# A change to a kernel

A Trainium2 kernel in raw Bass. Each change is traced through the code before it is run; then its result is given, and at the end why.

## The inputs

From the reference program:

~~~python
D_MODEL = 1024
BATCH = 1
SEQ = 2048
DEPTH = 1
DEC_BATCH = 8
DEC_SEQ = 8
PAST_LEN = 16384
PAGE_SIZE = 128
N_MEM = 256
MIX_WIDTH = 2 * D_MODEL
ML_WIDTH = D_MODEL
ML_HEADS = 4
ML_HEAD_DIM = ML_WIDTH // ML_HEADS
CONV_CH = D_MODEL // 2
CONV_K = 3
XA_WIDTH = D_MODEL // 2
XA_HEADS = 4
XA_HEAD_DIM = XA_WIDTH // XA_HEADS
CHUNK = 64
EPS = 1e-6
IN_SIZES = [ML_WIDTH] * 5 + [ML_HEADS, ML_HEADS] + [CONV_CH] * 4 + [XA_WIDTH] * 2
IN_COLS = sum(IN_SIZES)
kernel_name = "hybrid_mlstm_shortconv_memxattn_step"
_drawn_inputs = setup_inputs
def setup_inputs(seed: int = 0) -> dict:
    key = jax.random.key(seed)
    ks = jax.random.split(key, 20)
    nrm = jax.random.normal
    f32 = jnp.float32
    x_prompt = nrm(ks[0], (BATCH, SEQ, D_MODEL), f32)
    x_sample = nrm(ks[1], (DEC_BATCH, DEC_SEQ, D_MODEL), f32)
    state_mlstm_C = 0.05 * nrm(ks[2], (DEPTH, DEC_BATCH, ML_HEADS, ML_HEAD_DIM, ML_HEAD_DIM), f32)
    state_mlstm_n = 0.5 * nrm(ks[3], (DEPTH, DEC_BATCH, ML_HEADS, ML_HEAD_DIM), f32)
    state_mlstm_m = jax.random.uniform(ks[4], (DEPTH, DEC_BATCH, ML_HEADS), f32, 0.0, 4.0)
    state_conv = 0.5 * nrm(ks[5], (DEPTH, DEC_BATCH, CONV_K - 1, CONV_CH), f32)
    cache_mem_k = nrm(ks[6], (DEPTH, DEC_BATCH, N_MEM, XA_HEADS, XA_HEAD_DIM), f32)
    cache_mem_v = nrm(ks[7], (DEPTH, DEC_BATCH, N_MEM, XA_HEADS, XA_HEAD_DIM), f32)
    mem_prompt = nrm(ks[8], (BATCH, N_MEM, D_MODEL), f32)
    g_norm = 1.0 + 0.05 * nrm(ks[9], (DEPTH, D_MODEL), f32)
    w_in = nrm(ks[10], (DEPTH, D_MODEL, IN_COLS), f32) * D_MODEL ** -0.5
    forget_bias = jnp.tile(jnp.linspace(3.0, 6.0, ML_HEADS, dtype=f32), (DEPTH, 1))
    b_if = jnp.concatenate([0.1 * nrm(ks[11], (DEPTH, ML_HEADS), f32),
                            forget_bias + 0.1 * nrm(ks[12], (DEPTH, ML_HEADS), f32)], axis=-1)
    g_head = 1.0 + 0.05 * nrm(ks[13], (DEPTH, ML_WIDTH), f32)
    conv_w = nrm(ks[14], (DEPTH, CONV_K, CONV_CH), f32) * CONV_K ** -0.5
    conv_b = 0.02 * nrm(ks[15], (DEPTH, CONV_CH), f32)
    g_mem = 1.0 + 0.05 * nrm(ks[16], (DEPTH, D_MODEL), f32)
    w_mem_kv = nrm(ks[17], (DEPTH, D_MODEL, 2 * XA_WIDTH), f32) * D_MODEL ** -0.5
    w_out = nrm(ks[18], (DEPTH, MIX_WIDTH, D_MODEL), f32) * MIX_WIDTH ** -0.5
    g_final = 1.0 + 0.05 * nrm(ks[19], (D_MODEL,), f32)
    return {"x_prompt": x_prompt, "x_sample": x_sample,
            "state_mlstm_C": state_mlstm_C, "state_mlstm_n": state_mlstm_n,
            "state_mlstm_m": state_mlstm_m, "state_conv": state_conv,
            "cache_mem_k": cache_mem_k, "cache_mem_v": cache_mem_v,
            "mem_prompt": mem_prompt,
            "g_norm": g_norm, "w_in": w_in, "b_if": b_if, "g_head": g_head,
            "conv_w": conv_w, "conv_b": conv_b, "g_mem": g_mem, "w_mem_kv": w_mem_kv,
            "w_out": w_out, "g_final": g_final}
def setup_inputs(seed=0):
    import zlib
    import numpy as np
    out = dict(_drawn_inputs(seed))
    spreads = {}
    factors = {'g_head': 2.912, 'conv_b': 8.0, 'cache_mem_k': 3.737, 'cache_mem_v': 2.917}
    for name, (base, spread) in spreads.items():
        noise = np.random.default_rng([zlib.crc32(name.encode()), seed]).standard_normal(out[name].shape)
        drawn = base * np.exp(spread * noise) if base else spread * noise
        out[name] = __import__('jax').numpy.asarray(drawn.astype(out[name].dtype))
    for name, factor in factors.items():
        out[name] = (out[name] * factor).astype(out[name].dtype)
    return out
~~~

## The kernel

This version passes the check below. Parts that the changes do not touch are left out, as marked.

~~~python
from contextlib import ExitStack
import concourse.bass as bass
from concourse import mybir
F32 = mybir.dt.float32
F32R = mybir.dt.float32r
ALU = mybir.AluOpType
ACT = mybir.ActivationFunctionType
AX = mybir.AxisListType
P = 128
D = 1024
KD = D // P
T = 2048
DB, DT = 8, 8
TS = DB * DT
TT = T + TS
NT = T // P
# ... lines 17 to 21 left out
EPS = 1e-6
# ... lines 23 to 27 left out
KM = 8
SQ = 32
# ... lines 30 to 41 left out
def layer(nc, x_prompt, x_sample, st_C, st_n, st_m, st_conv, mem_k, mem_v, mem_prompt,
          g_norm, w_in, b_if, g_head, conv_w, conv_b, g_mem, w_mem_kv, w_out, g_final,
          y_prompt, y_sample, C_prompt, n_prompt, m_prompt, conv_prompt, mk_prompt, mv_prompt,
          C_sample, n_sample, m_sample, conv_sample):
    ctx = ExitStack()
    with ctx:
        S, X, M = (Semaphores(nc, stage) for stage in ("proj", "attend", "recur"))
        ctx.enter_context(nc.allow_non_contiguous_dma(reason="small states and gates change their layout"))
        def dram(name, shape):
            return nc.dram_tensor(name, shape, F32, kind="Internal").ap()
        def sb(c, name, shape, dt=F32, side="left"):
# ... lines 53 to 59 stand in the diff
            mkT=dram("scr_mkT", (P, H, NM)),
            wc=dram("scr_wc", (H * NT + H * DB,)))
        bank = [ctx.enter_context(nc.psum_tensor(f"bank{i}", [P, 512], F32)) for i in range(8)]
        ident = sb(ctx, "ident", [P, P])
        columns = gate_columns(lambda *a: sb(ctx, *a))
        def overlay(at, name, shape, dt=F32):
            with ExitStack() as c:
                if at:
                    sb(c, "to_" + name, [P, at // 4])
                return sb(c, name, shape, dt)
        last_y = overlay(0, "last_y", [P, 2, KM, P], F32R)
        raw = sb(ctx, "raw", [P, KD, 512])
# ... lines 72 to 78 stand in the diff
        with ExitStack() as c01:
            wstage = sb(c01, "wstage", [P, D])
            spare = sb(c01, "spare", [P, 640])
            xh = sb(c01, "xh", [P, 7, 4, HALF], F32R)
            with ExitStack() as c:
                sb(c, "xl_front", [P, 28 * HALF - (SLOTS + 2) * D])
                rows = sb(c, "rows", [P, SLOTS, D])
                gm, junk = sb(c, "gm", [P, D]), sb(c, "junk", [P, D])
            xl = sb(c01, "xl", [P, 7, 4, HALF], F32R)
            with ExitStack() as c:
                project(nc, block, S, X, lambda *a: sb(c, *a), bank, ident, w, xf, convw, wstage, xh, xl, rows, gm, junk, raw, work, yh, yl,
# ... lines 90 to 96 left out
        wmh, wml = sb(ctx, "wm_h", [P, KM, D], F32R), sb(ctx, "wm_l", [P, KM, D], F32R)
        late_w = tuple(overlay(4 * 4 * D * i, name, [P, 4, D], F32R) for i, name in enumerate(("x_wx_h", "x_wx_l")))
        res = overlay(46080, "x_res", [P, 2, D])
# ... lines 100 to 110 left out
def tile_rows(ap, t):
    return ap[t * P:(t + 1) * P, :]
# ... lines 113 to 115 left out
PASS = 2 * HALF
# ... lines 117 to 124 left out
    at = a - PASS * s
    out = []
    for half in range(2):
# ... lines 128 to 155 left out
    at = FIRST_COLUMN[kind] + 2 * P * i
# ... lines 157 to 210 left out
def project(nc, block, S, X, sb, bank, ident, w, xf, convw, wstage, xh, xl, rows, gmem, junk, raw, work, yh, yl, columns, x_prompt, x_sample,
# ... lines 212 to 244 left out
    gi, gf, gF, gt, gz, gw = (sb(n, [R96, P]) for n in ("gi", "gf", "gF", "gt", "gz", "gw"))
# ... lines 246 to 249 left out
    yc = work[:, PASS + 2:2 * PASS + 2]
    th = (work[:, 0:PASS], work[:, PASS + 2:2 * PASS + 2])
# ... lines 252 to 266 left out
    def backs(u, kh):
        src = bank[2 * (u % 2) + kh].ap().rearrange("p (k n) -> p k n", k=4)
# ... lines 269 to 287 left out
        s, at = q // UNITS_A_PASS, place(q) - after
        return at // EVERY if s < PASSES - 1 and at >= 0 and at % EVERY == 0 and at // EVERY < 6 else None
    def dest(q, n):
        s, kind, i = JOBS[q]
        c = slice(PASS * s, PASS * (s + 1))
        to, at = {"qk": (w["qk"], 2 * i), "z": (w["z"], 2 * i),
                  "qx": (w["xa"], 2 * i), "zx": (w["xa"], 4 + 2 * i), "cv": (w["yc"], i)}[kind]
        return to[at + n, :, c]
    def store_squares(sp, q, n, sem):
# ... lines 297 to 299 left out
        to = w["vob"][("v", "o", "qk").index(kind), PASS // SQ * s:PASS // SQ * s + groups]
# ... lines 301 to 316 left out
    def _(sp):
        def load_rows(u):
            wait(sp, S["x_turned"], u - SLOTS + 1)
            src = mem_prompt[0, u * P:(u + 1) * P, :] if u < 2 else x_rows(x_prompt, x_sample, 0, u - 2)
            sp.dma_start(rows[:row_count(u), u % SLOTS, :], src).then_inc(S[f"rows_loaded{u % SLOTS}"], 16)
# ... lines 322 to 342 left out
        for half in range(2):
            sp.dma_start(bif[64 * half:64 * half + 8, :], b_if[0].rearrange("(a b) -> a b", b=1)).then_inc(S["bif_loaded"], 16)
        def load(q):
# ... lines 346 to 351 left out
            for cols, src in pair_weights(w_in, *JOBS[q][1:]):
                sp.dma_start(wraw[:, r % 2, :, cols], src).then_inc(S[f"raw_loaded{r % 2}"], 16)
        def store(q):
            if q < 0:
                return
            if JOBS[q][1] == "gate":
                s = JOBS[q][0]
                sp.wait_ge(S["gate_evacuated"], s + 1)
                for j in range(4):
                    at = PASS * s + HALF * (j // 2)
                    sp.dma_start(w["gate"][8 * (j % 2):8 * (j % 2) + 8, at:at + HALF],
                                 gst[32 * j:32 * j + 8, :]).then_inc(S["gate_out"], 16)
                return
            kind, p = JOBS[q][1], CN.pair[q] % 2
            for n in stored_rows(kind)[::-1]:
                if kind in ("z", "zx"):
                    sp.wait_ge(S["post"], CN.posted[q][0] + 2 - n)
                elif kind == "cv":
                    sp.wait_ge(S["post"], CN.posted[q][0] + 1)
                else:
                    sp.wait_ge(S["out_dve"], 3 * CN.pair[q] + (2 if n else 3))
                    if n:
                        sp.wait_ge(S["out_pool"], CN.pair[q] + 1)
                if kind in ("v", "o"):
                    store_squares(sp, q, n, S[f"stored{p}{n}"])
                else:
                    sp.dma_start(dest(q, n), stage[:, p, n, :]).then_inc(S["late_stored"] if q == N - 1 else S[f"stored{p}{n}"], 16)
                if kind == "qk" and JOBS[q][2] >= 4:
                    store_squares(sp, q, n, S[f"stored{p}{n}"])
# ... lines 381 to 395 left out
        def gate_chain(q):
# ... lines 397 to 424 left out
            if at in tables:
# ... lines 426 to 435 left out
                if name == "a":
                    sp.dma_start(w["wc"].rearrange("(r a) -> r a", a=1), gf[:, P - 1:P]).then_inc(S["wc_stored"], 16)
# ... lines 438 to 445 left out
        def conv_weight(q):
            k = (q - G - 1) // 6
            if q > G and (q - G) % 6 == 1 and k < 4:
                wait(sp, S["wc_low"], k)
                sp.dma_start(wstage[:, :], w_out[0, (KM + k) * P:(KM + k + 1) * P, :]).then_inc(S["wstage_loaded"], 16)
        def next_stage(q):
            if q == N - 2:
                sp.wait_ge(S["post"], CN.posts)
                sources = (w["mkT"], w["xa"][0:H, :, 0:P].rearrange("f p t -> p f t"), w["yc"][:, :, 0:P].rearrange("f p t -> p f t"))
                for (a, b), src in zip(WORK_PARTS, sources):
                    sp.dma_start(work[:, a:b].rearrange("p (h t) -> p h t", h=4), src).then_inc(X["first_inputs"], 16)
# ... lines 457 to 485 left out
    def _(pool):
        pool.memset(eps[:, :], EPS).then_inc(S["eps_ready"], 1)
        pool.memset(ident[:, :], 0.0).then_inc(S["ident_zero"], 1)
# ... lines 489 to 510 left out
        def add(q):
            if JOBS[q][1] == "gate":
                return
            r = CN.pair[q]
            pool.wait_ge(S["snap"], 4 * r + 4)
            before_write(pool, q, 1)
            pool.tensor_tensor(outputs(q)[1][1], snap[:, 3, :], snap[:, 1, :], ALU.add).then_inc(S["out_pool"], 1)
# ... lines 518 to 534 left out
        def sums(q):
# ... lines 536 to 538 left out
            done = sum(len(pieces(x + 1, i)) for x in range(s + 1) for i in range(6))
# ... lines 540 to 556 left out
    def _(pe):
# ... lines 558 to 617 left out
        done = [0]
# ... lines 619 to 688 left out
    def _(act):
# ... lines 690 to 727 left out
        def tanh(q, n):
# ... lines 729 to 733 left out
            dst = thc[:, :] if kind == "cv" else th[n]
# ... lines 735 to 788 left out
        def squares(q):
# ... lines 790 to 797 left out
            done = turned_before(s, i)
            wait(act, S["x_back0"], done)
            wait(act, S["x_back1"], done)
            for half in range(2):
                act.activation(bank[6 + half][:n, :], xin[:n, 512 * half:512 * (half + 1)], ACT.Square,
                               accum_out=ss[:n, i, half:half + 1]).then_inc(S["x_squared"], 1)
        def back(q):
# ... lines 805 to 811 left out
            src = bank[6].ap().rearrange("p (k n) -> p k n", k=4)
            for half, to, n, at in pieces(s + 1, i):
                act.activation(xf[:, HOME[half, 0], :, to:to + n], src[:, :, at:at + n], ACT.Copy).then_inc(S["x_back0"], 1)
        def square_rows(u):
# ... lines 816 to 818 left out
            act.activation(junk[:n, :], rows[:n, u % SLOTS, :], ACT.Square, accum_out=ss1[:n, c]).then_inc(S["rows_squared"], 1)
            act.wait_ge(S["rows_squared"], u + 1)
            act.activation(sd1[:n, c], ss1[:n, c], ACT.Sqrt, scale=1.0 / D, bias=eps[:n, :]).then_inc(S["std_ready"], 1)
        def rows_back(u):
            act.wait_ge(S["x_turned"], u + 1)
            for dst, src in backs(u, 0):
                act.activation(dst, src, ACT.Copy).then_inc(S["back0"], 1)
# ... lines 826 to 847 left out
        def memory_out(q, i):
# ... lines 849 to 856 left out
            if q == 0 and i in (3, 5):
                act.wait_ge(S["kv_copied"], 4)
                for n in (i - 3, i - 2):
                    st, kv = n // 2, n % 2
                    dst = (mk_prompt, mv_prompt)[kv][0, 0].rearrange("s h d -> s (h d)")[st * P:(st + 1) * P, :]
                    act.dma_start(dst, kvs[:, n, :]).then_inc(S["kv_stored"], 16)
# ... lines 863 to 869 left out
        def next_stage(q, i):
            if q != N - 1:
                return
            if i == 1:
                act.wait_ge(X["first_inputs"], 48)
                act.activation(yh[:, 0:4, :], yc0, ACT.Copy).then_inc(X["cv_high"], 1)
            if i == 4:
                act.wait_ge(X["nb_ready"], 1)
                act.wait_ge(S["wc_low"], 4)
                for g in range(4):
                    act.activation(pr0[:, g, :], bank[g // 2][:, (g % 2) * NM:(g % 2 + 1) * NM], ACT.Exp,
                                   bias=nb0[:, g:g + 1], scale=XA_SCALE, accum_out=sums0[:, g:g + 1]).then_inc(X["exp_ready"], 1)
# ... lines 882 to 901 left out
    def _(dve):
# ... lines 903 to 905 left out
        def w_low(q, b):
# ... lines 907 to 909 left out
            high, _, low = halves(q, b)
            dve.tensor_tensor(low, source(q, b), high.bitcast(F32), ALU.subtract).then_inc(S["w_low"], 1)
# ... lines 912 to 916 left out
        def evacuate(q, i):
# ... lines 918 to 922 left out
            out, src, add, n = {3: (c11, h, 0, 0), 5: (c12, g, 2, 1), 6: (c21, h, 3, 0)}[i]
# ... lines 924 to 926 left out
            dve.tensor_tensor(out, src, snap[:, add, :], ALU.add).then_inc(S["out_dve"], 1)
        tanhs = [0]
        def gated(q, n):
# ... lines 930 to 932 left out
            dve.scalar_tensor_tensor(c, th[n], 1.0, c, ALU.add, ALU.mult).then_inc(S["post"], 1)
# ... lines 934 to 986 left out
        def gate_conv(q, part):
# ... lines 988 to 997 left out
            if part == 2:
                ch.sync()
                dve.scalar_tensor_tensor(b, yc[:, :], 0.5, z, ALU.mult, ALU.mult).then_inc(S["post"], 1)
# ... lines 1001 to 1018 left out
        def gate_chain(q, i):
# ... lines 1020 to 1024 left out
            if (at, i) == (6, 2):
                ch.sync()
                dve.scalar_tensor_tensor(gt[:, :], gf[:, :], -1.0, gf[:, :], ALU.mult, ALU.max).then_inc(S["gate_abs"], 1)
# ... lines 1028 to 1069 left out
        def back(q):
# ... lines 1071 to 1076 left out
            src = bank[7].ap().rearrange("p (k n) -> p k n", k=4)
            for half, to, n, at in pieces(s + 1, i):
                dve.tensor_copy(xf[:, HOME[half, 1], :, to:to + n], src[:, :, at:at + n]).then_inc(S["x_back1"], 1)
# ... lines 1080 to 1092 left out
        def rows_back(u):
            dve.wait_ge(S["x_turned"], u + 1)
            for dst, src in backs(u, 1):
                dve.tensor_copy(dst, src).then_inc(S["back1"], 1)
# ... lines 1097 to 1135 left out
        def next_stage(q, i):
            if q != N - 1:
                return
            if i == 2:
                dve.wait_ge(X["cv_high"], 1)
                dve.tensor_tensor(yl[:, 0:4, :], yc0, yh[:, 0:4, :].bitcast(F32), ALU.subtract).then_inc(X["cv_split"], 1)
# ... lines 1142 to 1170 left out
TILES = NT + 1
# ... lines 1172 to 1188 left out
def attend(nc, block, before, S, overlay, bank, w, ident, raw, work, convw, area, nT, mask, smask, kv, late_w, res, yh, yl, wmh, wml, gh,
# ... lines 1190 to 1193 left out
    late_h, late_l = late_w
    conv_h, conv_l = convw[:, 0], convw[:, 1]
    wxh, wxl = ([*(c[:, k, :] for k in range(4)), *(a[:, k, :] for k in range(4))]
# ... lines 1197 to 1207 left out
    yc = (yc0, four(area[:, 4608:5120]))
# ... lines 1209 to 1215 left out
    OUT, SCORE, TURN, PV, SPARE = (6, 7), (0, 1), (2, 3), 4, 5
# ... lines 1217 to 1221 left out
    at = {job: n for n, job in enumerate(jobs)}
# ... lines 1223 to 1231 left out
    def width(t):
# ... lines 1233 to 1238 stand in the diff
            if 0 < t < NT:
# ... lines 1240 to 1245 left out
        def load_c(t):
            if 0 < t < TILES:
                wait(sp, S["cv_split"], t - 1)
                sp.dma_start(yc[t % 2][:, :, 0:width(t)], w["yc"][:, :, cols(t)].rearrange("f p t -> p f t")).then_inc(S[f"yc_loaded{t % 2}"], 16)
        def load_x(t):
            if t < TILES:
                wait(sp, S[f"acc_stored{t % 2}"], 16 * (t // 2))
                src = tile_rows(x_rows, t) if t < NT else x_smp
                sp.dma_start(res[0:width(t), t % 2, :], src).then_inc(S[f"x_loaded{t % 2}"], 16)
        def store(t):
            sp.wait_ge(S["res_added"], 2 * t + 2)
            done = S["last_sums_stored"] if t >= NT - 1 else S[f"acc_stored{t % 2}"]
            sp.dma_start(w["acc"][t * P:t * P + width(t), :], res[0:width(t), t % 2, :]).then_inc(done, 16)
# ... lines 1259 to 1268 left out
        for t in range(TILES):
# ... lines 1270 to 1277 left out
            if t == 2:
                sp.dma_start(sxa[:, :, :], w["xa"][:, :, T:TT].rearrange("f p t -> p f t")).then_inc(S["s_xa_loaded"], 16)
# ... lines 1280 to 1317 left out
    def _(pe):
# ... lines 1319 to 1377 left out
        def turn_n():
            pe.wait_ge(S["s_n_loaded"], 16)
            for d in range(2):
                m = pe.transpose(bank[SPARE][:, d * DB * H:(d + 1) * DB * H], nrow[:, d * P:(d + 1) * P],
                                 ident[:DB * H, :DB * H])
            m.then_inc(S["s_n_turned"], 1)
        def out_conv(t, halves=(0, 1)):
            pe.wait_ge(S["cv_split"], t + 1)
            for k in range(4):
                for n in halves:
                    if k == 0:
# ... lines 1389 to 1396 stand in the diff
            pe.wait_ge(S["xa_split"], t + 1)
            for n in range(2):
                for k in range(4, KM):
                    if t == 0 and n == 0:
                        pe.wait_ge(S["wx_low"], k - 3)
                    out, c = bank[OUT[n]][:, :], slice(512 * n, 512 * (n + 1))
                    pe.matmul(out, yh[:, k, :], wxh[k][:, c], start=False, stop=False)
                    pe.matmul(out, yh[:, k, :], wxl[k][:, c], start=False, stop=False)
                    m = pe.matmul(out, yl[:, k, :], wxh[k][:, c], start=False, stop=(k == KM - 1))
# ... lines 1406 to 1439 left out
    def _(act):
        def wx_high(k):
            act.wait_ge(S[f"wx_loaded{(k - 4) // 2}"], 32)
            act.activation(wxh[k], late_weights(raw)[:, k - 4, :], ACT.Copy).then_inc(S["wx_high"], 1)
        def conv_high(t):
            if t < TILES:
                wait(act, S[f"yc_loaded{t % 2}"], 16 * ((t + 1) // 2))
                wait(act, S["cv_used"], t)
                act.activation(yh[:, 0:4, 0:width(t)], yc[t % 2][:, :, 0:width(t)], ACT.Copy).then_inc(S["cv_high"], 1)
        def xa_high(t):
# ... lines 1450 to 1454 left out
            act.activation(yh[:, 4:8, 0:width(t)], xst[:, :, :] if t < NT else sy[:, :, :], ACT.Copy).then_inc(S["xa_high"], 1)
        def exps(n):
# ... lines 1457 to 1460 left out
            for g in range(4):
                act.activation(pr[:, g, :], bank[SCORE[g // 2]][:, (g % 2) * NM:(g % 2 + 1) * NM], ACT.Exp,
                               bias=nb[:, g:g + 1], scale=XA_SCALE, accum_out=sums[:, g:g + 1]).then_inc(S["exp_ready"], 1)
# ... lines 1464 to 1479 left out
        def wm_high(k):
            if 0 <= k < KM:
# ... lines 1482 to 1484 left out
                act.activation(wmh[:, k, :], wst[k % 2], ACT.Copy, scale=gh[:, k:k + 1]).then_inc(S["wm_high"], 1)
# ... lines 1486 to 1521 left out
    def _(dve):
        ch = Chain(dve, S["x_step"])
        def wx_low(k):
# ... lines 1525 to 1527 left out
            dve.tensor_tensor(wxl[k], late_weights(raw)[:, k - 4, :], wxh[k].bitcast(F32), ALU.subtract).then_inc(S["wx_low"], 1)
        def wm_low(k):
            if 0 <= k < KM:
                dve.wait_ge(S["wm_high"], k + 1)
                dve.scalar_tensor_tensor(wml[:, k, :], wst[k % 2], gh[:, k:k + 1], wmh[:, k, :].bitcast(F32), ALU.mult,
                                         ALU.subtract).then_inc(S["wm_low"], 1)
# ... lines 1534 to 1540 stand in the diff
                return
            dve.wait_ge(S[f"s_K_loaded{b % 4}"], 64 * (b // 4 + 1))
            dve.transpose(KT[:, b, :, :].rearrange("p h s -> p (h s)"), ksq[:, b % 4, :]).then_inc(S["s_KT_ready"], 1)
# ... lines 1544 to 1550 stand in the diff
                return
            for i in range(2):
# ... lines 1553 to 1577 left out
        def add(t):
            r = slice(0, width(t))
            dve.wait_ge(S[f"x_loaded{t % 2}"], 16 * (t // 2 + 1))
            for n in range(2):
                c = slice(512 * n, 512 * (n + 1))
                dve.wait_ge(S["out_summed"], 2 * t + n + 1)
                dve.tensor_tensor(res[r, t % 2, c], res[r, t % 2, c], bank[OUT[n]][r, :], ALU.add).then_inc(S["res_added"], 1)
# ... lines 1585 to 1615 left out
    def _(pool):
        pool.wait_ge(S["out_summed"], 2)
        pool.wait_ge(S["res_added"], 2)
        pool.wait_ge(S["wm_high"], 1)
        pool.wait_ge(S["acc_stored0"], 16)
# ... lines 1621 to 1632 left out
def recur(nc, block, before, S, overlay, bank, w, ident, raw, last_y, work, wide, syhl, area, nT, mask, smask, columns, late_w, res, yh, yl,
# ... lines 1634 to 1636 left out
    ACC = 3
# ... lines 1638 to 1642 left out
    th = [th0, wide[:, 0:1024]]
    qs = wide[:, 1024:2048].rearrange("p (f t) -> p f t", f=8)
    kw = [a.rearrange("p (h d) -> p h d", h=H) for a in (wide[:, 2048:3072], overlay(22560, "m_kw1", [P, D])[:, :])]
    kb = overlay(18464, "m_kb", [P, D])
    C = wide[:, 3072:5128].rearrange("p (h d e) -> p h d e", h=H, d=2)
    sC = (wide[:, 5128:7184].rearrange("p (b d e) -> p b d e", b=4, d=2), overlay(0, "m_s_C", [P, 4, 2, HE]))
# ... lines 1649 to 1652 left out
    svo_wide, svo_last = wide[:, 7760:8144], overlay(35072, "m_s_vo", [P, P])
    svo = [*(svo_wide[:, a * P:(a + 1) * P] for a in range(3)), svo_last[:, :]]
    nm, sw = (work[:, i * H * P:(i + 1) * H * P].rearrange("p (h t) -> p h t", h=H) for i in range(2))
# ... lines 1656 to 1662 stand in the diff
    half, den, rden, ssq, msq, rinv, coef = (few[:, H * i:H * (i + 1)] for i in range(7))
    sden, srden, sssq, smsq, srinv, scoef = (few[:, 28 + i:29 + i] for i in range(6))
    ones_of, ors = few[:, 34:38], few[:, 38:38 + TILES]
# ... lines 1666 to 1677 stand in the diff
        return (last_y[:, 0], last_y[:, 1]) if t == NT - 1 else (yh[:, :, :], yl[:, :, :])
    def updates_before(t):
        return 8 * t + units_before(t)
    def units_before(t):
        return sum(back_of(x) is not None for x in range(t))
# ... lines 1683 to 1711 left out
    def _(sp):
        def early(t):
# ... lines 1714 to 1716 left out
            if t >= 2:
# ... lines 1718 to 1720 left out
                sp.wait_ge(S["nm_ready"], t - 1)
# ... lines 1722 to 1731 left out
        def key_squares(t):
            if SQUARES_FROM <= t < NT:
                wait(sp, S["keys_turned"], t - SQUARES_FROM)
                load_squares(sp, w, 2, kb[:, :], t, S["kb_loaded"])
        def gates(t):
            if 0 < t < NT:
                sp.wait_ge(S["y_split"], 2 * t)
                load_rows(sp, w, "z", z, t, S["z_loaded"])
        def residual(s):
# ... lines 1741 to 1747 stand in the diff
            for d in range(2):
                at = slice(d * P, (d + 1) * P)
                sp.dma_start(C_sample[0, 4 * i:4 * i + 4, h, at, :].rearrange("b p e -> p b e"),
                             sC[p][:, :, d, 0:HD]).then_inc(S[f"s_stored{p}"], 16)
        sp.wait_ge(before["cv_used"], TILES)
        sp.wait_ge(S["s_padded"], 3)
        values(1)
        load_unit(sp, 0, rest=False)
        load_unit(sp, 0, states=False)
# ... lines 1757 to 1762 left out
        load_unit(sp, 1)
# ... lines 1764 to 1770 stand in the diff
        for t in range(NT):
# ... lines 1772 to 1786 left out
        sp.dma_start(n_prompt[0, 0].rearrange("h (a p) -> p h a", p=P), C[:, :, :, HD]).then_inc(S["state_stored"], 16)
# ... lines 1788 to 1793 stand in the diff
    @block.gpsimd
    def _(pool):
        def ahead(t):
# ... lines 1797 to 1808 left out
            pool.tensor_tensor(nm[:, :, :], br[p][:, 0, :, :], mask[:, :].unsqueeze(1).broadcast_to([P, H, P]),
                               ALU.add).then_inc(S["nm_ready"], 1)
# ... lines 1811 to 1824 left out
        def power(ready, value, ss, ms, out, scale, done):
            pool.wait_ge(S[ready], value)
            pool.tensor_scalar(ms, ss, scale, EPS, ALU.mult, ALU.add).then_inc(S["pool_step"], 1)
            steps[0] += 1
            pool.wait_ge(S["pool_step"], steps[0])
            n = out.shape[1]
# ... lines 1831 to 1837 stand in the diff
        for t in range(NT):
# ... lines 1839 to 1842 left out
            if front_of(t) is not None:
# ... lines 1844 to 1855 stand in the diff
            p = t % 2
# ... lines 1857 to 1863 left out
            for i in range(8):
                m = pe.transpose(bank[1 + i // 4][:, (i % 4) * P:(i % 4 + 1) * P], qk[:, p, 8 + i, :], ident[:, :])
# ... lines 1866 to 1917 left out
        def unit_update(t, u):
            pe.wait_ge(S["t1_ready"], 4 * t + 4)
            pe.wait_ge(S["den_ready"], t + 1)
            for d in range(2):
                for b in range(4):
                    r = slice(32 * b, 32 * b + 32)
                    m = pe.matmul(bank[1 + b][:, d * HD:(d + 1) * HD], skw[r, d, :], sv[r, u % 2, 0:HD], start=True,
                                  stop=True, skip_group_check=True)
# ... lines 1926 to 1957 stand in the diff
            pe.wait_ge(*unit_loads(u))
            pe.wait_ge(S["t1_ready"], 4 * (2 * u) + 4)
            pe.wait_ge(S["den_ready"], 2 * u + 1)
            for a in range(4):
                m = pe.transpose(bank[3][:, a * P:(a + 1) * P], svo[a], ident[:, :])
# ... lines 1963 to 2053 left out
                turn_y(t)
        for g in range(16):
# ... lines 2056 to 2063 stand in the diff
            if t >= NT:
                return
            act.wait_ge(S["nm_ready"], t + 1)
# ... lines 2067 to 2082 left out
        def squares(t):
# ... lines 2084 to 2086 left out
            for h in range(H):
                act.wait_ge(S["t1_ready"], 4 * t + h + 1)
                wait(act, S["squares_ready"], 4 * t + h)
# ... lines 2090 to 2099 stand in the diff
            if t == 0:
                act.wait_ge(before["first_loaded"], 16 * 5)
# ... lines 2102 to 2112 left out
        def y_high(t):
# ... lines 2114 to 2119 left out
                act.wait_ge(S["st_summed"], NT - 1)
            for i in range(2):
# ... lines 2122 to 2131 stand in the diff
                act.wait_ge(S["s_gates_loaded"], 16)
            act.wait_ge(S["s_nm_ready"], u + 1)
# ... lines 2134 to 2138 left out
        def unit_square(u):
# ... lines 2140 to 2143 left out
            act.activation(th[0][:, 0:HD], so[:, u % 2, :], ACT.Square, scale=srden[:, :],
                           accum_out=sssq[:, :]).then_inc(S["s_squared"], 1)
# ... lines 2146 to 2148 left out
        for t in range(NT):
            u = back_of(t)
            weights(t + 1)
            if t >= 2:
                out_square(t - 2)
                act.wait_ge(S["out_squared"], t - 1)
# ... lines 2155 to 2167 left out
            if t >= 2:
                store(t - 2)
        out_square(NT - 2)
        act.wait_ge(S["s_y_out"], 2 * UNITS)
        act.activation(syh, sy, ACT.Copy).then_inc(S["s_y_high"], 1)
# ... lines 2173 to 2191 stand in the diff
        for tile in (skp.ap(), svo_last[:, :]):
            dve.memset(tile, 0.0).then_inc(S["s_padded"], 1)
        dve.wait_ge(before["xa_split"], TILES)
        for p in range(2):
            dve.memset(v1[p][:, :, HD:HE], 1.0).then_inc(S["ones"], 1)
        dve.memset(half, -0.5).then_inc(S["set"], 1)
        dve.memset(oss, 1.0).then_inc(S["set"], 1)
        dve.memset(osl, 1.0).then_inc(S["set"], 1)
# ... lines 2200 to 2205 left out
        dve.wait_ge(before["cv_used"], TILES)
# ... lines 2207 to 2215 stand in the diff
            dve.wait_ge(S["w_ready"], 4 * t + 4)
            dve.wait_ge(S["st_summed"], t + 1)
            wait(dve, S["num_summed"], 4 * t)
# ... lines 2219 to 2236 stand in the diff
            for i in range(2):
# ... lines 2238 to 2241 left out
        def y_low(t):
            for i in range(2):
                dve.wait_ge(S["y_high"], 2 * t + i + 1)
                high, low = (a[:, 4 * i:4 * i + 4, :] for a in split_y(t))
                dve.tensor_tensor(low, z[:, 4 * i:4 * i + 4, :], high.bitcast(F32), ALU.subtract).then_inc(S["y_split"], 1)
        def turn_v(t, a):
            if t >= NT:
                return
            if t == 0:
                dve.wait_ge(before["first_loaded"], 16 * 5)
                dve.wait_ge(before["wm_low"], KM)
# ... lines 2253 to 2257 left out
        def turn_keys(t):
# ... lines 2259 to 2262 left out
            dve.transpose(kw[t % 2], kb[:, :].rearrange("p (h d) -> p h d", h=H)).then_inc(S["keys_turned"], 1)
        def turn_o(t):
# ... lines 2265 to 2270 left out
            dve.transpose(th[t % 2], vo[:, 1, :]).then_inc(S["o_turned"], 1)
# ... lines 2272 to 2364 left out
        for t in range(NT):
# ... lines 2366 to 2402 left out
            y_gate(t)
# ... lines 2404 to 2420 stand in the diff
        "w_out", "g_final"]
_OUTS = [(1, T, D), (DB, DT, D), (1, 1, H, HD, HD), (1, 1, H, HD), (1, 1, H), (1, 1, 2, CC), (1, 1, NM, H, XD),
# ... lines 2423 to 2434 left out
~~~

## The check

Each version is built for the chip and then run in the instruction-level simulator with its race detector on. The run must end, and the outputs must be finite and agree with the reference within bounds. A version can fail by a data race, a semaphore race, a deadlock, NaN or inf, wrong values, a read of memory that it has not written, or a refusal by the build. The simulator fills memory that was never written with NaN and refuses most reads of bytes that still belong to an earlier tile. The race detector takes semaphore waits and drains, with what follows from them, as order. Queue order serves between TensorE's matmuls and transposes, except in the row-tile case below; on another engine it does not order a compute instruction's write after an earlier compute instruction's read, whatever the distance. It also counts as data races, when nothing orders them, two engines on one PSUM bank and 32-partition quadrant, reads included; two matmuls from different row tiles of one tiling mode into one bank and quadrant; and two Pool instructions in which different Q7 cores both read or both write the same 16 partitions, the cores being counted from each operand's start partition. A wait on an engine's compute instruction covers its earlier compute instructions. Most reads of SBUF or PSUM bytes last written under another tensor's name are refused, padding included.

## Change 1, to the kernel above

~~~diff
--- before.py
+++ after.py
@@ -53,7 +53,7 @@
             return c.enter_context(nc.sbuf_tensor(name, shape, dt, side=side))
         w = dict(
             qk=dram("scr_qk", (16, P, TT)), xa=dram("scr_xa", (8, P, TT)), vo=dram("scr_vo", (16, P, TS)), vob=dram("scr_vob", (3, T // SQ, SQ, SQ, SQ)), z=dram("scr_z", (8, P, TT)),
-            yc=dram("scr_yc", (4, P, TT)), acc=dram("scr_acc", (TT, D)),
+            yc=dram("scr_yc", (4, P, TT)), acc=dram("scr_acc", (TT + TS, D)),
             gate=dram("scr_gate", (16, TT)), negr=dram("scr_negr", (H, TT)),
             a=dram("scr_a", (H, TT)), g=dram("scr_g", (H, TT)), ws=dram("scr_ws", (H, TT)),
             em=dram("scr_em", (H, TT)), last=dram("scr_last", (2, H * NT)), mprev=dram("scr_mprev", (H * NT,)),
@@ -72,7 +72,7 @@
         work = sb(ctx, "work", [P, 2112])
         xf = overlay(0, "xf", [P, 7, 4, HALF])
         wide = overlay(0, "m_wide", [P, 8 * D])
-        syhl = overlay(4 * D, "m_s_y", [P, 2, 8, TS], F32R)
+        syhl = overlay(4 * D, "m_s_y", [P, 8, 2, TS], F32R)
         convw = sb(ctx, "convw", [P, 2, 4, D], F32R)
         yh, yl = (overlay(137216 + 4 * D * i, name, [P, KM, P], F32R) for i, name in enumerate(("out_yh", "out_yl")))
         block = ctx.enter_context(nc.Block())
@@ -1233,6 +1233,8 @@
         return P if t < NT else TS
     def cols(t):
         return slice(t * P, t * P + width(t))
+    def low(t, k):
+        return yl[:, k:k + 4, :] if t < NT else yh[:, k:k + 4, TS:P]
     @block.sync
     def _(sp):
         def load_q(t):
@@ -1389,8 +1391,9 @@
                         wait(pe, S["res_added"], 2 * (t - 1) + n + 1)
                     out, c = bank[OUT[n]][:, :], slice(512 * n, 512 * (n + 1))
                     pe.matmul(out, yh[:, k, :], wxh[k][:, c], start=(k == 0), stop=False)
-                    pe.matmul(out, yh[:, k, :], wxl[k][:, c], start=False, stop=False)
-                    m = pe.matmul(out, yl[:, k, :], wxh[k][:, c], start=False, stop=False)
+                    m = pe.matmul(out, yh[:, k, :], wxl[k][:, c], start=False, stop=False)
+                    if t < NT:
+                        m = pe.matmul(out, yl[:, k, :], wxh[k][:, c], start=False, stop=False)
             if halves[-1]:
                 m.then_inc(S["cv_used"], 1)
         def out_xa(t):
@@ -1534,7 +1537,7 @@
         def conv_low(t):
             if t < TILES:
                 dve.wait_ge(S["cv_high"], t + 1)
-                dve.tensor_tensor(yl[:, 0:4, 0:width(t)], yc[t % 2][:, :, 0:width(t)], yh[:, 0:4, 0:width(t)].bitcast(F32),
+                dve.tensor_tensor(low(t, 0), yc[t % 2][:, :, 0:width(t)], yh[:, 0:4, 0:width(t)].bitcast(F32),
                                   ALU.subtract).then_inc(S["cv_split"], 1)
         def turn_keys(b):
             if not 0 <= b < DB:
@@ -1544,7 +1547,7 @@
         def xa_low(t):
             dve.wait_ge(S["xa_high"], t + 1)
             src = xst[:, :, :] if t < NT else sy[:, :, :]
-            dve.tensor_tensor(yl[:, 4:8, 0:width(t)], src, yh[:, 4:8, 0:width(t)].bitcast(F32),
+            dve.tensor_tensor(low(t, 4), src, yh[:, 4:8, 0:width(t)].bitcast(F32),
                               ALU.subtract).then_inc(S["xa_split"], 1)
         def largest(n):
             if n >= len(jobs):
@@ -1656,7 +1659,7 @@
     sy = work[:, 1024:1536].rearrange("p (f t) -> p f t", f=8)
     nrow = work[0:DB * H, 1536:1792]
     skw = work[:, 1792:2048].rearrange("p (d x) -> p d x", d=2)
-    oss, oms, osl = work[:, 2064:2081], work[:, 2081:2098], work[:, 2098:2100]
+    oss, oms, osl = work[:, 2064:2081], work[:, 2081:2098], work[:, 2098:2102]
     so, gf = overlay(8224, "m_s_o", [P, 2, HD]), overlay(10272, "m_gf", [P, D])
     acc = (overlay(46080, "m_acc0", [P, D]), overlay(50176, "m_acc1", [P, D]), overlay(14368, "m_acc2", [P, D]))
     few = overlay(32768, "m_few", [P, 64])
@@ -1666,12 +1669,12 @@
     skp = overlay(33024, "m_s_kp", [P, 2, 2, P])
     sv = overlay(35584, "m_s_v", [P, 2, HE])
     sgc, swsc, semc = (columns["sg"][:, n] for n in range(3))
-    syh, syl = syhl[:, 0], syhl[:, 1]
+    syh, syl = syhl[:, :, 0, :], syhl[:, :, 1, :]
+    fold = kb[:, 0:TS]
     late_h, late_l = late_w
     LAST_X = 2 * TILES
     OUT, SPARE, DC = (6, 7), 5, (0, 5)
-    def width(t):
-        return P if t < NT else TS
+    SOUT, FOLD = (1, 2), (3, 4)
     def unit(u):
         return u // 4, u % 4
     def split_y(t):
@@ -1741,7 +1744,7 @@
             if s < TILES:
                 p, t = s % ACC, s
                 wait(sp, S[f"y_stored{p}"], 16 * (s // ACC))
-                sp.dma_start(acc[p][0:width(t), :], w["acc"][t * P:t * P + width(t), :]).then_inc(S[f"acc_loaded{p}"], 16)
+                sp.dma_start(acc[p][:, :], w["acc"][t * P:(t + 1) * P, :]).then_inc(S[f"acc_loaded{p}"], 16)
         def store_unit(u):
             (i, h), p = unit(u), u % 2
             sp.wait_ge(S["s_C_updated"], 4 * (u + 1))
@@ -1764,7 +1767,7 @@
         out_gates(2)
         sp.dma_start(gf[:, :], row_bcast(g_final, P)).then_inc(S["gf_loaded"], 16)
         sp.wait_ge(before["res_added"], LAST_X)
-        sp.dma_start(w["acc"][T:TT, :], res[0:TS, 0, :]).then_inc(before["last_sums_stored"], 16)
+        sp.dma_start(w["acc"][T:T + P, :], res[:, 0, :]).then_inc(before["last_sums_stored"], 16)
         sp.wait_ge(before["acc_stored0"], 16 * 8)
         sp.wait_ge(before["acc_stored1"], 16 * 7)
         sp.wait_ge(before["last_sums_stored"], 32)
@@ -1788,6 +1791,10 @@
         store_unit(UNITS - 1)
         sp.wait_ge(S["s_n_out"], 1)
         sp.dma_start(n_sample[0].rearrange("b h d -> (b h) d"), nrow[:, :]).then_inc(S["state_stored"], 16)
+        for n in range(2):
+            c = slice(512 * n, 512 * (n + 1))
+            sp.wait_ge(S["s_out_ready"], n + 1)
+            sp.dma_start(y_sample.rearrange("b t d -> (b t) d")[:, c], acc[NT % ACC][0:TS, c]).then_inc(S[f"y_stored{NT % ACC}"], 16)
         sp.wait_ge(S["state_stored"], 48)
         sp.wait_ge(S["s_stored0"], 32 * 4)
         sp.wait_ge(S["s_stored1"], 32 * 4)
@@ -1831,7 +1838,14 @@
             pool.tensor_tensor(out, ms, half[:, 0:n], ALU.pow).then_inc(S[done], 1)
         def out_norm(t):
             power("out_squared", t + 1, oss[:, t:t + 1], oms[:, t:t + 1], ors[:, t:t + 1], 1.0 / D, "out_rstd")
+        def half_norm(t, squared, begun, mean, done):
+            pool.wait_ge(S[squared], 1)
+            pool.tensor_scalar(oms[:, t:t + 1], oss[:, t:t + 1], 1.0 / D, EPS, ALU.mult, ALU.add).then_inc(S[begun], 1)
+            pool.wait_ge(S[mean], 1)
+            pool.tensor_tensor(ors[:, t:t + 1], osl[:, 2 * (NT - t) + 1:2 * (NT - t) + 2], half[:, 0:1], ALU.pow).then_inc(S[done], 1)
         ahead(0)
+        pool.wait_ge(before["acc_stored0"], 16 * 8)
+        pool.memset(res[TS:P, 0, :], 0.0).then_inc(S["rows_cleared"], 1)
         pool.wait_ge(before["cv_used"], TILES)
         pool.wait_ge(before["qk_loaded"], 32)
         pool.wait_ge(S["set"], 3)
@@ -1844,12 +1858,9 @@
                 ahead_unit(front_of(t))
             if t >= 2:
                 out_norm(t - 2)
-        for t in range(NT - 2, NT):
-            out_norm(t)
-        pool.wait_ge(S["last_squared"], 1)
-        pool.tensor_scalar(oms[:, NT:TILES], oss[:, NT:TILES], 1.0 / D, EPS, ALU.mult, ALU.add).then_inc(S["last_begun"], 1)
-        pool.wait_ge(S["last_mean"], 1)
-        pool.tensor_tensor(ors[:, NT:TILES], osl[:, 1:2], half[:, 0:1], ALU.pow).then_inc(S["out_rstd"], 1)
+        out_norm(NT - 2)
+        half_norm(NT, "s_out_squared", "s_out_begun", "s_out_mean", "s_out_rstd")
+        half_norm(NT - 1, "last_squared", "last_begun", "last_mean", "out_rstd")
     @block.tensor
     def _(pe):
         def turn_keys(t):
@@ -1926,32 +1937,41 @@
             m.then_inc(S["s_dC_summed"], 1)
         def out_part(s, g):
             t, n, k = s, g // KM, g % KM
-            h, l = (syh, syl) if t == NT else split_y(t)
+            h, l = split_y(t)
             if n == 0:
-                if t < NT:
-                    pe.wait_ge(S["y_split"], 2 * t + k // 4 + 1)
-                else:
-                    pe.wait_ge(S["s_y_split"], 1)
+                pe.wait_ge(S["y_split"], 2 * t + k // 4 + 1)
             if k == 0:
                 if s:
                     pe.wait_ge(S["res_added"], 2 * (s - 1) + n + 1)
                 else:
                     pe.wait_ge(before["res_added"], LAST_X - 1 + n)
                     pe.wait_ge(before["wm_low"], KM)
-            out, c = bank[OUT[n]][0:width(t), :], slice(512 * n, 512 * (n + 1))
+            out, c = bank[OUT[n]][:, :], slice(512 * n, 512 * (n + 1))
             pe.matmul(out, h[:, k, :], wmh[:, k, c], start=(k == 0), stop=False)
             pe.matmul(out, h[:, k, :], wml[:, k, c], start=False, stop=False)
             m = pe.matmul(out, l[:, k, :], wmh[:, k, c], start=False, stop=(k == KM - 1))
             if k == KM - 1:
                 m.then_inc(S["out_summed"], 1)
+        def out_samples():
+            pe.wait_ge(S["s_y_split"], 1)
+            for n in range(2):
+                for k in range(KM):
+                    y, c = syhl[:, k, :, :].rearrange("p a t -> p (a t)"), slice(512 * n, 512 * (n + 1))
+                    pe.matmul(bank[SOUT[n]][:, :], y, wmh[:, k, c], start=(k == 0), stop=False)
+                    m = pe.matmul(bank[SOUT[n]][:, :], y, wml[:, k, c], start=False, stop=(k == KM - 1))
+                m.then_inc(S["s_out_summed"], 1)
+        def fold_samples(n):
+            pe.wait_ge(S["s_res_added"], n + 1)
+            pe.wait_ge(S["fold_set"], 1)
+            pe.matmul(bank[FOLD[n]][0:TS, :], fold, acc[NT % ACC][:, 512 * n:512 * (n + 1)], start=True,
+                      stop=True).then_inc(S["s_folded"], 1)
         def last_group(g):
             n, k = g // 4, g % 4
             if g == 0:
                 pe.wait_ge(before["xa_split"], TILES)
             out, c = bank[OUT[n]][:, :], slice(512 * n, 512 * (n + 1))
             pe.matmul(out, yh[:, 4 + k, :], late_h[:, k, c], start=False, stop=False)
-            pe.matmul(out, yh[:, 4 + k, :], late_l[:, k, c], start=False, stop=False)
-            m = pe.matmul(out, yl[:, 4 + k, :], late_h[:, k, c], start=False, stop=(k == 3))
+            m = pe.matmul(out, yh[:, 4 + k, :], late_l[:, k, c], start=False, stop=(k == 3))
             if k == 3:
                 m.then_inc(before["out_summed"], 1)
         def unit_turn_vo(u):
@@ -2056,8 +2076,11 @@
             out_part(NT - 1, g)
             if g == 7:
                 turn_n()
-        for g in range(16):
-            out_part(NT, g)
+                out_samples()
+            if g == 9:
+                fold_samples(0)
+            if g == 10:
+                fold_samples(1)
     @block.scalar
     def _(act):
         def weights(t):
@@ -2090,10 +2113,9 @@
                 act.activation(th[1 - p][:, 0:HD], th[p][:, h * HD:(h + 1) * HD], ACT.Square,
                                scale=rden[:, h:h + 1], accum_out=ssq[:, h:h + 1]).then_inc(S["squares_ready"], 1)
         def out_square(s):
-            r = slice(0, width(s))
             act.wait_ge(S["res_added"], 2 * s + 2)
             wait(act, S["out_squared"], s)
-            act.activation(th[1 - s % 2][r, :], acc[s % ACC][r, :], ACT.Square, accum_out=oss[r, s:s + 1]).then_inc(S["out_squared"], 1)
+            act.activation(th[1 - s % 2], acc[s % ACC][:, :], ACT.Square, accum_out=oss[:, s:s + 1]).then_inc(S["out_squared"], 1)
         def gates(t):
             if t >= NT:
                 return
@@ -2122,10 +2144,8 @@
                 act.wait_ge(S["y_gated"], 2 * t + i + 1)
                 act.activation(split_y(t)[0][:, 4 * i:4 * i + 4, :], z[:, 4 * i:4 * i + 4, :], ACT.Copy).then_inc(S["y_high"], 1)
         def store(s):
-            t = s
             act.wait_ge(S["out_ready"], s + 1)
-            dst = tile_rows(y_prompt[0], t) if t < NT else y_sample.rearrange("b t d -> (b t) d")
-            act.dma_start(dst, acc[s % ACC][0:width(t), :]).then_inc(S[f"y_stored{s % ACC}"], 16)
+            act.dma_start(tile_rows(y_prompt[0], s), acc[s % ACC][:, :]).then_inc(S[f"y_stored{s % ACC}"], 16)
         def unit_front(u):
             (i, h), p = unit(u), u % 2
             if u == 0:
@@ -2173,19 +2193,24 @@
         act.wait_ge(S["s_n_back"], 1)
         act.activation(nrow[:, :], bank[SPARE][:DB * H, 0:HD], ACT.Copy).then_inc(S["s_n_out"], 1)
         store(NT - 2)
-        out_square(NT - 1)
-        store(NT - 1)
+        def last_square(n):
+            act.wait_ge(S["res_added"], 2 * (NT - 1) + n + 1)
+            to = (oss[:, NT - 1:NT], osl[:, 2:3])[n]
+            act.activation(th[0][:, 512 * n:512 * (n + 1)], acc[(NT - 1) % ACC][:, 512 * n:512 * (n + 1)], ACT.Square,
+                           accum_out=to).then_inc(S["last_squared"], 1)
+        last_square(0)
         for n in range(2):
-            act.wait_ge(S["res_added"], 2 * NT + n + 1)
+            act.wait_ge(S["s_folded"], n + 1)
             to = (oss[0:TS, NT:TILES], osl[0:TS, 0:1])[n]
-            act.activation(th[0][0:TS, 512 * n:512 * (n + 1)], acc[NT % ACC][0:TS, 512 * n:512 * (n + 1)], ACT.Square,
-                           accum_out=to).then_inc(S["last_squared"], 1)
+            act.activation(th[1][0:TS, 512 * n:512 * (n + 1)], bank[FOLD[n]][0:TS, :], ACT.Square,
+                           accum_out=to).then_inc(S["s_out_squared"], 1)
+        last_square(1)
         for n in range(2):
-            act.wait_ge(S["out_ready"], NT + n + 1)
-            act.dma_start(y_sample.rearrange("b t d -> (b t) d")[:, 512 * n:512 * (n + 1)],
-                          acc[NT % ACC][0:TS, 512 * n:512 * (n + 1)]).then_inc(S[f"y_stored{NT % ACC}"], 16)
+            c = slice(512 * n, 512 * (n + 1))
+            act.wait_ge(S["out_ready"], NT - 1 + n + 1)
+            act.dma_start(tile_rows(y_prompt[0], NT - 1)[:, c], acc[(NT - 1) % ACC][:, c]).then_inc(S[f"y_stored{(NT - 1) % ACC}"], 16)
         for p in range(ACC):
-            act.wait_ge(S[f"y_stored{p}"], 16 * (len(range(p, TILES, ACC)) + (p == NT % ACC)))
+            act.wait_ge(S[f"y_stored{p}"], 16 * (len(range(p, TILES, ACC)) + (p == NT % ACC) + (p == (NT - 1) % ACC)))
     @block.vector
     def _(dve):
         ch = Chain(dve, S["m_step"])
@@ -2207,9 +2232,10 @@
         dve.memset(svo_wide, 0.0).then_inc(S["s_padded"], 1)
         def last_add(n):
             dve.wait_ge(before["x_loaded0"], 16 * (NT // 2 + 1))
+            dve.wait_ge(S["rows_cleared"], 1)
             dve.wait_ge(before["out_summed"], LAST_X - 1 + n)
             c = slice(512 * n, 512 * (n + 1))
-            dve.tensor_tensor(res[0:TS, 0, c], res[0:TS, 0, c], bank[OUT[n]][0:TS, :], ALU.add).then_inc(before["res_added"], 1)
+            dve.tensor_tensor(res[:, 0, c], res[:, 0, c], bank[OUT[n]][:, :], ALU.add).then_inc(before["res_added"], 1)
         def score_weights(t):
             if t >= NT:
                 return
@@ -2219,18 +2245,28 @@
             dve.scalar_tensor_tensor(sw[:, :, :], bank[0].ap().rearrange("p (h t) -> p h t", h=H), K_SCALE, nm,
                                      ALU.mult, ALU.mult).then_inc(S["sw_ready"], 1)
         def add(s, halves=(0, 1)):
-            r = slice(0, width(s))
             dve.wait_ge(S[f"acc_loaded{s % ACC}"], 16 * (s // ACC + 1))
             for n in halves:
                 c = slice(512 * n, 512 * (n + 1))
                 dve.wait_ge(S["out_summed"], 2 * s + n + 1)
-                dve.tensor_tensor(acc[s % ACC][r, c], acc[s % ACC][r, c], bank[OUT[n]][r, :], ALU.add).then_inc(S["res_added"], 1)
+                dve.tensor_tensor(acc[s % ACC][:, c], acc[s % ACC][:, c], bank[OUT[n]][:, :], ALU.add).then_inc(S["res_added"], 1)
+        def add_samples():
+            dve.wait_ge(S[f"acc_loaded{NT % ACC}"], 16 * (NT // ACC + 1))
+            for n in range(2):
+                c = slice(512 * n, 512 * (n + 1))
+                dve.wait_ge(S["s_out_summed"], n + 1)
+                dve.tensor_tensor(acc[NT % ACC][:, c], acc[NT % ACC][:, c], bank[SOUT[n]][:, :], ALU.add).then_inc(S["s_res_added"], 1)
+        def half_mean(t, squared, begun, mean):
+            at = 2 * (NT - t)
+            dve.wait_ge(S[begun], 1)
+            dve.wait_ge(S[squared], 2)
+            dve.scalar_tensor_tensor(osl[:, at + 1:at + 2], osl[:, at:at + 1], 1.0 / D, oms[:, t:t + 1], ALU.mult,
+                                     ALU.add).then_inc(S[mean], 1)
         def final_norm(s):
-            r = slice(0, width(s))
             if s == 0:
                 dve.wait_ge(S["gf_loaded"], 16)
             dve.wait_ge(S["out_rstd"], s + 1)
-            dve.scalar_tensor_tensor(acc[s % ACC][r, :], acc[s % ACC][r, :], ors[r, s:s + 1], gf[r, :],
+            dve.scalar_tensor_tensor(acc[s % ACC][:, :], acc[s % ACC][:, :], ors[:, s:s + 1], gf[:, :],
                                      ALU.mult, ALU.mult).then_inc(S["out_ready"], 1)
         def y_gate(t):
             wait(dve, S["z_loaded"], 16 * t)
@@ -2404,17 +2440,22 @@
             y_low(t)
         dve.wait_ge(S["s_y_high"], 1)
         dve.tensor_tensor(syl, sy, syh.bitcast(F32), ALU.subtract).then_inc(S["s_y_split"], 1)
+        dve.tensor_tensor(fold, ident[:, 0:TS], ident[:, TS:P], ALU.add).then_inc(S["fold_set"], 1)
         final_norm(NT - 2)
-        add(NT - 1)
-        final_norm(NT - 1)
-        add(NT)
-        dve.wait_ge(S["last_begun"], 1)
-        dve.wait_ge(S["last_squared"], 2)
-        dve.scalar_tensor_tensor(osl[:, 1:2], osl[:, 0:1], 1.0 / D, oms[:, NT:TILES], ALU.mult, ALU.add).then_inc(S["last_mean"], 1)
-        dve.wait_ge(S["out_rstd"], TILES)
+        add(NT - 1, (0,))
+        add_samples()
+        half_mean(NT, "s_out_squared", "s_out_begun", "s_out_mean")
+        dve.wait_ge(S["s_out_rstd"], 1)
         for n in range(2):
             c = slice(512 * n, 512 * (n + 1))
-            dve.scalar_tensor_tensor(acc[NT % ACC][0:TS, c], acc[NT % ACC][0:TS, c], ors[0:TS, NT:TILES], gf[0:TS, c], ALU.mult,
+            dve.scalar_tensor_tensor(acc[NT % ACC][0:TS, c], bank[FOLD[n]][0:TS, :], ors[0:TS, NT:TILES], gf[0:TS, c], ALU.mult,
+                                     ALU.mult).then_inc(S["s_out_ready"], 1)
+        add(NT - 1, (1,))
+        half_mean(NT - 1, "last_squared", "last_begun", "last_mean")
+        dve.wait_ge(S["out_rstd"], NT)
+        for n in range(2):
+            c = slice(512 * n, 512 * (n + 1))
+            dve.scalar_tensor_tensor(acc[(NT - 1) % ACC][:, c], acc[(NT - 1) % ACC][:, c], ors[:, NT - 1:NT], gf[:, c], ALU.mult,
                                      ALU.mult).then_inc(S["out_ready"], 1)
 _INS = ["x_prompt", "x_sample", "state_mlstm_C", "state_mlstm_n", "state_mlstm_m", "state_conv", "cache_mem_k",
         "cache_mem_v", "mem_prompt", "g_norm", "w_in", "b_if", "g_head", "conv_w", "conv_b", "g_mem", "w_mem_kv",
~~~

### Trace

1. Hunks in order.
- `scr_acc` grows to TT+TS = 2176 rows.
- `syhl` becomes [P,8,2,TS], same bytes.
- attend: `low(t,k)` sends the sample tile's low part to `yh[:, k:k+4, 64:128]`.
- `out_conv` drops the `yl` matmul for t = NT; `conv_low` and `xa_low` write `low`.
- `osl` grows to `work[:, 2098:2102]`.
- `syh`/`syl` are re-sliced; `fold = kb[:, 0:64]`; SOUT = banks 1,2; FOLD = banks 3,4.
- `residual` and the last `acc` store move 128 rows.
- SP stores `y_sample` on `s_out_ready`.
- Pool: `half_norm`, a memset of `res[64:128, 0, :]` (`rows_cleared`), and a new tail.
- PE: `out_samples`, `fold_samples`, `last_group` without `yl`, and a new tail.
- ACT: full-row `out_square` and `store`, `last_square`, squares of FOLD banks, new final counts.
- DVE: `last_add` on 128 rows, `add_samples`, `half_mean`, the `fold` write, and a new tail.

2. Arithmetic. Stationary columns 0:64 hold high and 64:128 hold low. Output rows 0:64 are h·(wh+wl) and rows 64:128 are l·(wh+wl). `fold[p,j] = ident[p,j] + ident[p,64+j]` adds row j and row 64+j. `res[64:128]` starts at zero, so x is counted once. In `out_samples`, `syhl[:, k]` as "(a t)" is 128 contiguous columns in the same order. The values are right.

3. Low writes into `yh` at t = 16. Is the write ordered after PE's reads of tile 15? `conv_low` waits `cv_high` ≥ 17, and `conv_high(16)` waited `cv_used` ≥ 16, so the order follows. The waits of `xa_high` are left out. The input `yh[..., 0:64]` and the output 64:128 are disjoint. `cv_used` still rides on the last matmul, since `m` is now set by the second one.

4. Memset of `res[64:128, 0]`. Slot 0 stores on `acc_stored0` are t = 0,2,…,14, eight of them, so 128. t = 15 goes to `last_sums_stored`. `store(14)` waited `res_added` ≥ 30, so `add(14)` is covered. `load_x(16)` writes only rows 0:64. `last_add` waits `rows_cleared`, and the 128-row store waits `res_added` ≥ 34. Rows 2048:2176 lie inside `scr_acc`. A deadlock needs `store(14)` to depend on later Pool work; it belongs to the earlier stage, and no printed line ties it to that. It is a single instruction that only writes, starting at partition 64.

5. Counts. `out_summed` ends at 32, and `add(15, n)` waits 31 and 32. `res_added` reaches 31 and 32, which `last_square(n)` waits. `out_squared` ends at 15, `out_rstd` at 15+1 = 16 = NT. `out_ready` is 15 after `final_norm(14)`, then 16 and 17, matching `NT - 1 + n + 1`. ACC = 3: p=0 has tiles 0,3,…,15, six, with 15 in halves, so 7. p=1 has 1,…,16, six, with 16 in halves, so 7. p=2 has 5. The formula agrees. `y_stored1` now also takes SP's two stores; these follow `s_out_ready`, which follows `acc_loaded1` ≥ 96, which follows the wait at 80 in `residual(16)`. No intermediate wait can be met wrongly.

6. Tail order for deadlock. PE: g=0..7, `turn_n`, `out_samples`, g=8, g=9, `fold(0)`, g=10, `fold(1)`, g=11..15. g=8 waits `res_added` ≥ 30, from `add(14)`. DVE: `s_y_split`, `fold_set`, `final_norm(14)`, `add(15,0)`, `add_samples`, `half_mean(16)`. ACT: `store(14)`, `last_square(0)`, two fold squares, `last_square(1)`. Pool: `half_norm(16)` then `half_norm(15)`. Each wait is fed by an earlier item of another queue, so no cycle appears. SP waits `s_n_out` before `s_out_ready`; ACT gives it before `store(14)`.

7. Banks 3 and 4, ACT against DVE. The Trainium skill, PSUM, says two engines reading one bank and quadrant collide. DVE's reads follow `half_mean`'s wait `s_out_squared` ≥ 2, so both ACT reads are finished. PE's write to bank 4 precedes ACT's n=1 read by `s_folded` ≥ 2, while ACT's n=0 read is in bank 3.

8. PE writes to banks 1–4 after earlier readers. `out_samples` waits only `s_y_split`, which follows all DVE work of the t loop and ACT's `s_y_high`, itself after ACT's loop. Banks 1–4 serve `unit_update` and `turn_keys`; their readers' lines are left out. If the last unit's state update lies in the DVE loop, it is covered. `unit_update` uses row tiles, but with a different tiling mode from these full matmuls.

9. DVE overwrites `acc[1][0:64]` after PE's fold reads: `s_out_squared` ≥ 2 follows `s_folded` ≥ 2, which closes it. It also follows DVE's own `add_samples` through `s_res_added`.

10. `fold` in `kb`. The last writer of `kb` is the SP load for `key_squares(15)`, the last reader the DVE `turn_keys(15)` transpose. The write is a same-engine write after a read. The wait `s_y_high` comes from ACT after `y_high(15)`, which waits `y_gated` ≥ 32; `y_gate(15)` is issued after the keys of tile 15 are turned, since tile 15 needs them. A wait on that DVE instruction covers earlier ones. The name is unchanged. The `ident` that it reads is old. Both inputs start at partition 0. The fold matmul has F32 operands on both sides, K=128, M=64, N=512.

11. Junk outputs on ACT. `last_square(0)` writes `th[0][:, 0:512]`, as the old `out_square(15)` did, after `res_added` ≥ 31. The fold squares write `th[1][0:64]`, where `out_square(14)` wrote junk. Is that earlier write covered? `store(14)` waits `out_ready` ≥ 15, which follows `out_rstd` ≥ 15 and `out_squared` ≥ 15. Closed by that chain. The four tail squares write disjoint ranges.

12. Statistics columns. t=16: at=0, `osl[:,0]` in, `osl[:,1]` out. t=15: at=2, columns 2 and 3; Pool reads `2*(NT-t)+1`, the same. All four columns are set by `memset(osl, 1.0)`, within 2112, so rows 64:128 for t=16 are written. `half_norm` waits `squared` ≥ 1, given by the instruction that accumulates into `oss`. Pool's pow follows its `tensor_scalar` through `begun` and `mean`. Between `out_norm(14)`'s pow and the next `tensor_scalar` lies `s_out_squared`, which follows `store(14)`. Between `half_norm(16)`'s pow and `half_norm(15)`'s `tensor_scalar`, the wait is `last_squared` ≥ 1, met earlier, so nothing orders them. They touch different bytes (`ors`, `osl`, `half` against `oss`, `oms`), and all operands start at partition 0, so the same cores serve the same partitions and the Q7 rule is not met.

13. Bank 6 and 7. `last_square` reads SBUF only. `add(15,1)` waits `out_summed` ≥ 32. `last_add` on 128 rows reads banks fully written by `out_conv`. The final in-place scaling of `acc[0]` follows `last_squared` ≥ 2. SP's `y_sample` half 0 is read while DVE writes half 1, which is disjoint.

14. Weighing. No printed line leaves a fault. The riskiest new access is `out_samples` writing banks 1 and 2 after unseen readers, closed by `pe.wait_ge(S["s_y_split"], 1)`; next is the `fold` write into `kb`, closed by `dve.wait_ge(S["s_y_high"], 1)`. The forecast is a pass, with a race on unseen lines the main remaining risk.

Verdict before the run: it passes the check (chance of passing: 66 in 100).

### Result

The version failed with a data race.

~~~text
RaceCondition: Serialization hazard (Pool instruction with Q7 core 4 writing SBUF partitions 64-79 then Pool instruction with Q7 core 0 writing SBUF partitions 64-79): the earlier instruction is Pool instruction #548 and engine Pool is only synchronized with Pool instructions through #547 when the current instruction issues; two Q7 cores both reading, or both writing, the same 16 SBUF partitions at the same time can corrupt data and hang the Pool engine (seen on trn2 hardware). Make the Pool engine wait for the earlier instruction's completion before it issues the current one.
Earlier instruction:
I-22309 :  PL TensorTensor wait:S[scores_summed_attend]>=36 out=[dt.float32@work_set:[[2112, 128], [1, 512]]] in=[dt.float32@area_set:[[8200, 128], [1, 512]], dt.float32@mask_set:[[128, 128], [0, 4], [1, 128]]] op=AluOpType.add  update:S[nm_ready_recur]++1
Current instruction:
I-22311 :  PL Memset wait:S[acc_stored0_attend]>=128 out=[dt.float32@x_res_set+131072:[[2048, 64], [1, 1024]]] mode=Const constant=0  update:S[rows_cleared_recur]++1
~~~

## Trying a fix

The message names two Pool instructions: #548, the addition that writes `nm` in `ahead(0)` and raises `nm_ready`, and the new memset of `res[TS:P, 0, :]`. Cores count from the operand's start partition, so core 4 serves partitions 64-79 in the addition and core 0 serves them in the memset. The wait for 128 on `acc_stored0` concerns attend's stores; Pool is synchronized only through #547. Different bytes do not help. The memset line set this off; step 4 noted partition 64 but missed the change of cores.

The repair needs a wait for `nm_ready` 1 before the memset. The same slip stands behind it: `cv_used`, `qk_loaded` and `set` do not follow `rows_cleared`, so the next Pool instruction starting at partition 0 likely clashes too. A wait for `rows_cleared` closes that side.

~~~diff
--- before.py
+++ after.py
@@ -1846,5 +1846,7 @@
         ahead(0)
         pool.wait_ge(before["acc_stored0"], 16 * 8)
+        pool.wait_ge(S["nm_ready"], 1)
         pool.memset(res[TS:P, 0, :], 0.0).then_inc(S["rows_cleared"], 1)
+        pool.wait_ge(S["rows_cleared"], 1)
         pool.wait_ge(before["cv_used"], TILES)
         pool.wait_ge(before["qk_loaded"], 32)
~~~

`nm_ready` reaches 1 with the addition of `ahead(0)`, as `weights(t)` waits `t + 1`, and `rows_cleared` reaches 1 with the memset. Both increments precede their waits in Pool's own queue, so neither wait adds a cycle, and every neighbour of the memset is ordered. No bytes or final counts change. The remaining risk is a fault in the change's tail, hidden so far, especially readers of the reused banks on left-out lines. A pass is likelier. Chance of passing: 76 in 100.

The patched version passed the check.

The run confirms that the two waits cure the fault; the patched version was not run on a chip. No run tested either wait alone. The one for `rows_cleared` is not proven to be needed, and rests on a guess that the next Pool instruction, on left-out lines, starts at partition 0. The change stays whole; Pool gives up any overlap of the memset with the Pool work on either side.

## Why change 1 failed

The deciding rule comes from the check's description: two Pool instructions in which different Q7 cores both write, or both read, the same 16 partitions are a race where nothing orders them, whatever the bytes. Before the change no memset stood behind `ahead(0)`, and the operands in the printed Pool code of that stage start at partition 0, so the same cores served the same partitions.

The message says that such a pair can corrupt data and hang the Pool engine, as seen on trn2. The Trainium skill, GPSIMD Engine Reference, agrees that consecutive Pool instructions are no barrier.

The trace in hindsight. Step 4 went wrong. It ended with "It is a single instruction that only writes, starting at partition 64." That recorded the deciding fact, the start partition, and treated write-only as harmless. It checked the bytes of `res` against DMAs and DVE, and never looked at the memset's Pool neighbours.

The printed code showed the neighbour in front: `ahead(0)` stands two lines above the memset. Step 12 applied this very rule to the `half_norm` pair, where all operands start at partition 0, but not to the one operand in the change's Pool code that starts at 64.

Step 14's "No printed line leaves a fault." was therefore false, since the addition, the call `ahead(0)` and the memset are all printed. It ranked `out_samples` and `fold` as the riskiest accesses, and the patched version passes with both untouched. The counts of step 5 hold on recount.

To carry over. When a change adds or moves a Pool instruction, or drops a wait between two of them, count the Q7 cores from each operand's start partition. Where two Pool instructions both read or both write the same 16 partitions through different cores, check that a semaphore wait or a drain, or what follows from them, orders the later one after the earlier one's completion. This holds even when the bytes are disjoint.
